# A change to a kernel

A Trainium2 kernel in Tile. Each change is traced through the code before it is run; then its result is given, and at the end why.

## The inputs

From the reference program:

~~~python
D_MODEL = 2048
BATCH = 1
SEQ = 512
DEPTH = 1
DEC_BATCH = 8
DEC_SEQ = 8
PAST_LEN = 1024
PAGE_SIZE = 128
N_RET_HEADS = 8
RET_DK = 128
RET_DV = 128
RET_CHUNK = 128
ROPE_BASE = 10000.0
N_DIFF_HEADS = 8
DIFF_D = 64
DIFF_DV = 2 * DIFF_D
Q_BLOCK = 128
N_BUCKETS = 32
MAX_EXACT = N_BUCKETS // 2
MAX_DISTANCE = 128
N_MEM = 256
N_XHEADS = 4
X_HEAD_DIM = 128
D_FF = -(-8 * D_MODEL // (3 * 256)) * 256
RMS_EPS = 1e-6
RET_W = N_RET_HEADS * RET_DV
DIFF_W = N_DIFF_HEADS * DIFF_DV
MIX_WIDTH = RET_W + DIFF_W
IN_COLS = (N_RET_HEADS * RET_DK, N_RET_HEADS * RET_DK, RET_W, RET_W,
           N_DIFF_HEADS * 2 * DIFF_D, N_DIFF_HEADS * 2 * DIFF_D, DIFF_W)
D_IN = sum(IN_COLS)
IN_SPLITS = tuple(int(v) for v in np.cumsum(IN_COLS)[:-1])
kernel_name = 'hymba_retention_diffattn_decoder_step'
~~~

The reference program's inputs, by name, type and shape:

~~~text
x_prompt: float32 [1, 512, 2048]
x_sample: float32 [8, 8, 2048]
cache_k: float32 [1, 80, 128, 8, 128]
cache_v: float32 [1, 80, 128, 8, 128]
state_ret: float32 [1, 8, 8, 128, 128]
cache_mem_k: float32 [1, 8, 256, 4, 128]
cache_mem_v: float32 [1, 8, 256, 4, 128]
page_table: int32 [8, 8]
mem_prompt: float32 [1, 256, 2048]
rel_bias: float32 [32, 8]
norm_pre_mix: float32 [1, 2048]
norm_post_mix: float32 [1, 2048]
norm_pre_x: float32 [1, 2048]
norm_post_x: float32 [1, 2048]
norm_pre_ffn: float32 [1, 2048]
norm_post_ffn: float32 [1, 2048]
norm_mem: float32 [1, 2048]
w_in: float32 [1, 2048, 7168]
w_out: float32 [1, 2048, 2048]
ret_gn: float32 [1, 1024]
diff_gn: float32 [1, 1024]
lam_q1: float32 [1, 64]
lam_k1: float32 [1, 64]
lam_q2: float32 [1, 64]
lam_k2: float32 [1, 64]
w_xq: float32 [1, 2048, 512]
w_xk: float32 [1, 2048, 512]
w_xv: float32 [1, 2048, 512]
w_xo: float32 [1, 512, 2048]
w_gate: float32 [1, 2048, 5632]
w_up: float32 [1, 2048, 5632]
w_down: float32 [1, 5632, 2048]
~~~

## The kernel

This version passes the check below. Parts that the changes do not touch are left out, as marked.

~~~python
import math
from contextlib import ExitStack
from types import SimpleNamespace
import numpy as np
import concourse.bacc as bacc
import concourse.bass as bass
import concourse.tile as tile
from concourse import mybir
from concourse._compat import with_exitstack
from concourse.bass_utils import run_bass_kernel_spmd
from concourse.masks import make_identity
F32 = mybir.dt.float32
# ... lines 13 to 19 left out
DRAM = bass.MemoryType.DRAM
P = 128
D = 2048
KT = D // P
TP, NB, TS = 512, 8, 8
NS = NB * TS
T = TP + NS
HN = T // 2
# ... lines 28 to 32 left out
DFF = 5632
FT = DFF // P
NFC = 5
# ... lines 36 to 39 left out
GPM, GQM, GPX, GQX, GPF, GQF, GMEM, GRET, GDIF = 0, 16, 32, 48, 64, 80, 96, 112, 120
@with_exitstack
def step_kernel(ctx: ExitStack, tc: tile.TileContext, a: dict, o: dict):
    nc = tc.nc
    V, S, G, TE, SY = nc.vector, nc.scalar, nc.gpsimd, nc.tensor, nc.sync
    def act(out, in_, func, **kw):
        S.activation(out, in_, func, **kw)
    cp = ctx.enter_context(tc.tile_pool(name="cp", bufs=1))
    wp = ctx.enter_context(tc.tile_pool(name="wp", bufs=2))
    tg = ctx.enter_context(tc.tile_pool(name="tg", bufs=5))
    ap_ = ctx.enter_context(tc.tile_pool(name="acts", bufs=1))
    dp = ctx.enter_context(tc.tile_pool(name="dp", bufs=1, space=DRAM))
    ident = cp.tile([P, P], F32, name="ident")
    make_identity(nc, ident)
    ones = cp.tile([P, P], F32, name="ones")
    G.memset(ones, 1.0)
    epst = cp.tile([P, 1], F32, name="epst")
    G.memset(epst, EPS)
    gains = cp.tile([P, 128], F32, name="gains")
    SY.dma_start(gains, a["gains"])
# ... lines 60 to 66 stand in the diff
        return tg.tile([P, T], F32, tag="t576", name=name)
    def halves(t):
        return t.rearrange("p (h n) -> p h n", h=2)
    def wraw(src, name, n=1024):
        raw = wp.tile([P, 1024], F32, tag="wraw", name=f"wr_{name}", bufs=3)
        SY.dma_start(raw[:, :n], src.rearrange("p a b -> p (a b)") if len(src.shape) == 3 else src)
        return raw[:, :n]
    def wsplit(raw, name, n=1024):
        hi = wp.tile([P, 1024], F32R, tag="whi", name=f"wh_{name}")[:, :n]
        act(hi, raw, AF.Copy)
        lo = wp.tile([P, 1024], F32R, tag="wlo", name=f"wl_{name}")[:, :n]
        V.tensor_tensor(lo, raw, hi.bitcast(F32), ALU.subtract)
        r = "p (k c) -> p k c"
        return hi.rearrange(r, c=P), lo.rearrange(r, c=P)
    def wload(src, name, n=1024):
        return wsplit(wraw(src, name, n), name, n)
    def split(hi, lo, src, gain=None):
        if gain is None:
            act(hi, src, AF.Copy)
            V.tensor_tensor(lo, src, hi.bitcast(F32), ALU.subtract)
        else:
            act(hi, src, AF.Copy, scale=gain)
            V.scalar_tensor_tensor(lo, src, gain, hi.bitcast(F32), ALU.mult, ALU.subtract)
    def xhalves(hi, lo):
        return (hi[:, :HN], lo[:, :HN]), (hi[:, HN:], lo[:, HN:])
    def mm3(outs, w, x, start, stop):
        whi, wlo = w
        for i, (ws, xi) in enumerate(((whi, 0), (whi, 1), (wlo, 0))):
            for po, h in outs:
                TE.matmul(po, ws, x[h][xi], start=start and i == 0, stop=stop and i == 2)
    def dpair(name):
        t = pd.tile([P, 2, 512], F32, tag="d", name=name)
        outs = [(t[:, 0, :HN], 0), (t[:, 1, :HN], 1)]
        return outs, [(t[:, :, :HN], halves)]
    def apair(name, bk=None):
        t0, t1 = (bk or bank)(name + "a"), (bk or bank)(name + "b")
        outs = [(t0[:, :HN], 0), (t1[:, :HN], 1)]
        return outs, [(t0[:, :HN], lambda t: t[:, :HN]), (t1[:, :HN], lambda t: t[:, HN:T])]
    def gemm_block(src, xs, evac, name, order=None):
        nk = len(xs)
        order = list(range(nk)) if order is None else order
        outs, parts = dpair(name)
        ws = None
        for i in range(nk):
            if i % 8 == 0:
                ws = wload(src[order[i] // 8], f"{name}_{i}")
            k = order[i]
            mm3(outs, (ws[0][:, k % 8, :], ws[1][:, k % 8, :]), xs[k], i == 0, i == nk - 1)
        evac(parts)
    def gemm_group(src, xs, evacs, name, order, prep, prs=None, pre=None, raw=None):
        nb = len(evacs)
        if prs is None:
            prs = [dpair(f"{name}_{j}") if j < 2 else apair(f"{name}_{j}") for j in range(nb)]
        for c in range(KT // 2):
            ws = wload(src[c], f"{name}_{c}", nb * 2 * P)
            for i in (2 * c, 2 * c + 1):
                if prep is not None:
                    prep(order[i])
            for i in (2 * c, 2 * c + 1):
                k = order[i]
                for j in range(nb):
                    wi = 2 * j + i - 2 * c
                    mm3(prs[j][0], (ws[0][:, wi, :], ws[1][:, wi, :]), xs[k], i == 0, i == KT - 1)
        if raw is not None:
            for j in range(nb):
                raw_evac(raw[j], prs[j][1])
        if pre is not None:
            pre()
        for j in range(nb):
            evacs[j](prs[j][1] if raw is None else None)
    def raw_evac(dst, parts, eng=0):
        for i, (ps, vw) in enumerate(parts):
            if i % 2 < eng:
                V.tensor_copy(vw(dst), ps)
            else:
                act(vw(dst), ps, AF.Copy)
    def bcast_rstd(accs, out, n, width, tag, bk=None, dve=True):
        accs = accs if isinstance(accs, list) else [accs]
        bk = bk or bank
        cw = next(c for c in (128, 96, 64) if width % c == 0)
        nch = width // cw
        pr = bk(f"{tag}_pr")
        for i in range(nch):
            for j, acc in enumerate(accs):
# ... lines 151 to 167 left out
        else:
            for i in range(nch):
                act(out[:cw, i * cw : (i + 1) * cw], ident[:cw, :cw], AF.Copy, scale=r[:cw, i : i + 1])
        nh = (width + 511) // 512
        w = width // nh
        pbs = [bk(f"{tag}_ps{i}") for i in range(nh)]
        for i in range(nh):
            TE.matmul(pbs[i][:, :w], ones[:cw], out[:cw, i * w : (i + 1) * w], start=True, stop=True)
        for i in range(nh):
# ... lines 177 to 179 left out
            else:
                act(o_, pbs[i][:, :w], AF.Copy)
    SL = [f"ac{i}" for i in range(32)] + [f"sx{i}" for i in range(24)]
    spool = {}
    def slot(i, name, dtype=F32):
        pool = ap_ if i < 32 else spool["s2"]
        return pool.tile([P, T], dtype, tag=SL[i], name=name)
    acts = [None] * KT
    def new_act(k, nm):
        hi, lo = slot(k, f"{nm}h{k}", F32R), slot(16 + k, f"{nm}l{k}", F32R)
        acts[k] = xhalves(hi, lo)
        return hi, lo
    NAT = list(range(KT))
# ... lines 193 to 197 left out
    def hl(t):
        return t[:, :HN], t[:, HN:]
    def strassen_env(fp, fbank):
        ops = [[None] * 8 for _ in range(7)]
        hx = [None] * KT
        xgs = [None] * KT
        wturn = [0]
        def w2(name):
            return fp.tile([P, 1024], F32, tag="wraw2", name=name, bufs=3)
        def mkpair(oh, ol, st, src, e0, e1):
            hi = slot(opslot(oh, st), f"oph{oh}_{st}", F32R)
            lo = slot(opslot(ol, st), f"opl{ol}_{st}", F32R)
            split(hi, lo, src)
            p = xhalves(hi, lo)
            ops[e0][st], ops[e1][st] = p
            return p
        def put_x(k, y, gain):
            st = k % 8
            xg = slot(opslot(OBH if k < 8 else OBL, st), f"xg{k}")
            act(xg, y, AF.Copy, scale=gain)
            xgs[k] = xg
            if k < 8:
                p0 = hl(slot(opslot(O11, st), f"op11_{st}", F32R))
                split(p0[0], p0[1], xg[:, :HN])
                ops[O11][st] = p0
                p1 = hl(fp.tile([P, T], F32R, tag="b12", name=f"b12_{st}", bufs=2))
                split(p1[0], p1[1], xg[:, HN:])
# ... lines 225 to 227 left out
        def build_t(st):
            b11, b12 = xgs[st][:, :HN], xgs[st][:, HN:]
            b21, b22 = xgs[st + 8][:, :HN], xgs[st + 8][:, HN:]
            ta = fp.tile([P, T], F32, tag="tt", name=f"ta{st}", bufs=2)
            tb = fp.tile([P, T], F32, tag="tt", name=f"tb{st}", bufs=2)
            V.tensor_tensor(ta[:, :HN], b12, b11, ALU.subtract)
            V.tensor_tensor(ta[:, HN:], b22, ta[:, :HN], ALU.subtract)
            V.tensor_tensor(tb[:, :HN], b22, b12, ALU.subtract)
            V.tensor_tensor(tb[:, HN:], b21, ta[:, HN:], ALU.subtract)
            mkpair(OAH, OAL, st, ta, OT1, OT2)
            mkpair(OBH, OBL, st, tb, OT3, OT4)
        def wsplit3(raw, name):
            i = wturn[0] % 3
            wturn[0] += 1
            if i < 2:
                return wsplit(raw, name)
            hi = fp.tile([P, 1024], F32R, tag="whi3", name=f"wh_{name}")
            act(hi, raw, AF.Copy)
            lo = fp.tile([P, 1024], F32R, tag="wlo3", name=f"wl_{name}")
            V.tensor_tensor(lo, raw, hi.bitcast(F32), ALU.subtract)
            r = "p (k c) -> p k c"
            return hi.rearrange(r, c=P), lo.rearrange(r, c=P)
        def strassen(b0, b1, nm):
            def raw2(name, src=None):
                t = w2(f"w2_{name}")
                if src is not None:
                    SY.dma_start(t, src.rearrange("p a b -> p (a b)"))
                return t
            X, Y, Z = fbank(f"X{nm}"), fbank(f"Y{nm}"), fbank(f"Z{nm}")
            def prod(bk, w, op, first):
                for st in range(8):
                    for i, (wx, xi) in enumerate(((0, 0), (0, 1), (1, 0))):
                        TE.matmul(
                            bk[:, :HN],
                            w[wx][:, st, :],
                            ops[op][st][xi],
                            start=first and st == 0 and i == 0,
                            stop=st == 7 and i == 2,
                            skip_group_check=True,
                        )
            def ctmp(name):
                return fp.tile([P, HN], F32, tag="ctmp", name=f"{name}{nm}", bufs=4)
            a11 = wraw(b0[0], f"a11{nm}")
            prod(X, wsplit3(a11, f"p1{nm}"), O11, True)
            p1 = ctmp("p1")
            act(p1, X[:, :HN], AF.Copy)
            yield None
            t0, t1 = t576(f"c0{nm}"), t576(f"c1{nm}")
            a21 = raw2(f"a21{nm}", b1[0])
            a22 = wraw(b1[1], f"a22{nm}")
            s1 = raw2(f"s1{nm}")
            V.tensor_tensor(s1, a21, a22, ALU.add)
            V.tensor_tensor(a21, a11, a21, ALU.subtract)
            V.tensor_tensor(a11, s1, a11, ALU.subtract)
            prod(Y, wsplit3(a11, f"p6{nm}"), OT2, True)
            u2 = ctmp("u2")
            V.tensor_tensor(u2, Y[:, :HN], p1, ALU.add)
            a12 = raw2(f"a12{nm}", b0[1])
            prod(X, wsplit3(a12, f"p2{nm}"), O21, False)
            act(t0[:, :HN], X[:, :HN], AF.Copy)
            V.tensor_tensor(a12, a12, a11, ALU.subtract)
            prod(Y, wsplit3(a21, f"p7{nm}"), OT3, False)
            u3 = ctmp("u3")
            V.tensor_tensor(u3, Y[:, :HN], p1, ALU.add)
            prod(Z, wsplit3(s1, f"p5{nm}"), OT1, True)
            V.tensor_tensor(t1[:, HN:], Z[:, :HN], u3, ALU.add)
            prod(Y, wsplit3(a22, f"p4{nm}"), OT4, False)
            V.tensor_tensor(t1[:, :HN], Y[:, :HN], p1, ALU.add)
            prod(Z, wsplit3(a12, f"p3{nm}"), O22, False)
            V.tensor_tensor(t0[:, HN:], Z[:, :HN], u2, ALU.add)
            yield t0, t1
        return SimpleNamespace(ops=ops, hx=hx, w2=w2, put_x=put_x, build_t=build_t, strassen=strassen)
    with ExitStack() as pha:
        cA = pha.enter_context(tc.tile_pool(name="cA", bufs=1))
        rstd = cA.tile([P, T], F32, name="rstd")
        qd = dp.tile([8, P, T], F32, name="qd")
        gd = dp.tile([8, P, T], F32, name="gd")
        rawd = dp.tile([7, P, T], F32, name="rawd")
        kdec = cA.tile([P, 16], F32, name="kdec")
        kvd = dp.tile([NS, 8, 2 * P], F32, name="kvd")
# ... lines 308 to 315 left out
        def prep_x(k):
            xk = t576(f"x{k}")
# ... lines 318 to 321 left out
            else:
                act(xk, xk, AF.Square)
                G.tensor_tensor(acc, acc, xk, ALU.add)
        inr = [t576(f"inr{j}") for j in range(4)]
        gemm_group(
# ... lines 327 to 332 left out
            prs=[apair(f"in{j}", fb1) for j in range(4)],
            raw=inr,
        )
        for i in range(3):
            S.dma_start(rawd[i], inr[i])
        for st in range(8):
# ... lines 339 to 349 left out
        V.tensor_tensor(ncoef[:, 1:2], lame[:, 1:2], lame[:, 0:1], ALU.subtract)
        V.tensor_scalar(ncoef[:, 1:2], ncoef[:, 1:2], -LAM_INIT, None, ALU.add)
        dgn = cA.tile([P, 8], F32, name="dgn")
        V.tensor_scalar(dgn, gains[:, GDIF : GDIF + 8], 1.0 - LAM_INIT, None, ALU.mult)
        pti = e1.w2("pti")[:, :64].bitcast(I32)
        SY.dma_start(pti, a["page_table"].to_broadcast([P, NB * NPG]))
        ptf = e1.w2("ptf")[:, :64]
# ... lines 357 to 362 left out
        V.tensor_scalar(idx, ptf, float(P), iof, ALU.mult, ALU.add)
# ... lines 364 to 366 left out
        ohp = e1.w2("ohp")[:33, :BW]
        SY.dma_start(ohp, a["oh_p"])
        biasd = [dp.tile([P, BW], F32, name=f"biasd{h}") for h in range(8)]
        br8d = dp.tile([8, BW], F32, name="br8d")
        def prep_bias():
            row = e1.w2("brow")[:8, :BW]
# ... lines 373 to 375 left out
            act(row[:, :512], p0[:8], AF.Copy)
            act(row[:, 512:], p1[:8, : BW - 512], AF.Copy)
# ... lines 378 to 386 left out
        selp = e1.w2("selp")[:, :128]
        SY.dma_start(selp, a["selp"])
        selc = cA.tile([P, 64], F32, name="selc")
        V.scalar_tensor_tensor(selc, selp[:, 64:128], ncoef[:, 1:2], selp[:, 0:64], ALU.mult, ALU.add)
        SY.dma_start(kdec, a["kdec"])
        RAW = {0: 0, 8: 1, 16: 2, 4: 3, 5: 4, 6: 5, 7: 6}
        def gate_out(h, t):
            V.tensor_tensor(t, t, rstd, ALU.mult)
            act(t, t, AF.Silu)
            S.dma_start(gd[h], t)
        def fin_in(b, t):
            h = b % 8
            if b >= 48 or 40 <= b < 48:
                V.tensor_tensor(t, t, rstd, ALU.mult)
                S.dma_start(o["vT" if b >= 48 else "kT"][h], t)
            elif b >= 32:
                V.scalar_tensor_tensor(t, t, 0.125, rstd, ALU.mult, ALU.mult)
                S.dma_start(qd[h], t)
            elif b >= 24:
                gate_out(h, t)
            else:
                S.dma_start(rawd[RAW[b]], t)
        units = [(32 + h, 40 + h) for h in range(8)] + [(48 + 2 * i, 49 + 2 * i) for i in range(4)]
        units += [(25, 26), (27, 28), (4, 5), (6, 7)]
        for n, (b0, b1) in enumerate(units):
            steps = e1.strassen(a["w_in"][b0], a["w_in"][b1], f"in{n}")
            next(steps)
# ... lines 414 to 416 left out
            ts = next(steps)
            if n == 1:
                prep_bias()
            for b, t in zip((b0, b1), ts):
                fin_in(b, t)
        ph1.close()
        pda = pha.enter_context(tc.tile_pool(name="pda", bufs=3, space=PSUM))
# ... lines 424 to 430 left out
        def half_block(src, xs, evac, name, order=NAT):
            ps = [None, None]
            ws = []
            for c in range(2):
                ws = wload(src[order[8 * c] // 8], f"{name}_{c}")
                for h in range(2):
                    if c == 0:
                        ps[h] = pda.tile([P, 512], F32, tag="d", name=f"{name}_{h}")
                    for i in range(8):
                        k = order[8 * c + i]
                        w = (ws[0][:, k % 8, :], ws[1][:, k % 8, :])
                        mm3([(ps[h][:, :HN], h)], w, xs[k], c == 0 and i == 0, c == 1 and i == 7)
            evac([(ps[0][:, :HN], lambda t: t[:, :HN]), (ps[1][:, :HN], lambda t: t[:, HN:T])])
# ... lines 444 to 454 left out
        for st in range(8):
            t = t576(f"xh{st}")
            SY.dma_start(t[:, :HN], a["xT"][st][:, HN:])
            p1 = hl(slot(opslot(OAH, st), f"xh{st}", F32R))
            split(p1[0], p1[1], t[:, :HN], gains[:, GPM + st : GPM + st + 1])
            acts[st] = (e1.ops[O11][st], p1)
# ... lines 461 to 465 left out
        def evac_mul(dst, parts, src):
            for ps, vw in parts:
                V.tensor_tensor(vw(dst), ps, vw(src), ALU.mult)
# ... lines 469 to 479 left out
        def load_bias(h):
            tb = t512(f"tb{h}")
            d = biasd[h]
            SY.dma_start(tb, bass.AP(tensor=d.tensor, offset=d.offset + 127, ap=[[BW - 1, P], [1, 512]]))
            return tb
# ... lines 485 to 514 left out
        def to_cols(on, nm, bk=None):
# ... lines 516 to 525 left out
        def diff_prompt(h):
# ... lines 527 to 531 left out
            tb = load_bias(h)
# ... lines 533 to 539 left out
            for qb in range(4):
# ... lines 541 to 543 left out
                for m in range(2):
                    ps = bank_a(f"s{h}_{qb}_{m}")
# ... lines 546 to 585 left out
        def sample_unit(b):
# ... lines 587 to 592 left out
            for e in range(2):
                src = qts[:, e::2, 8 * b : 8 * b + 8]
# ... lines 595 to 598 left out
            for c in range(2):
                ps = sbank(f"s{nm}_{c}")
                for c2 in range(4):
                    kc = kv_load(a["ck"], b * NPG + 4 * c + c2, f"k{nm}_{c}_{c2}")
                    for e in range(2):
                        for hp in range(4):
                            h = 2 * hp + e
                            TE.matmul(
# ... lines 607 to 611 left out
                                skip_group_check=True,
# ... lines 613 to 617 left out
            ps = sbank(f"sn{nm}")
            for e in range(2):
                for hp in range(4):
                    h = 2 * hp + e
                    TE.matmul(
# ... lines 623 to 627 left out
                        skip_group_check=True,
# ... lines 629 to 654 left out
            def ov(i, w, vals):
                for hp in range(4):
                    c0 = i * 64 + hp * 16
                    TE.matmul(
# ... lines 659 to 663 left out
                        skip_group_check=True,
# ... lines 665 to 715 left out
        def ret_dense(h):
# ... lines 717 to 728 left out
            block(16 + h, lambda parts: evac_mul(v, parts, rstd), f"rv{h}")
            return q, k, v
        def ret_head(h, q, k, v):
# ... lines 732 to 743 left out
            act(vn, pv, AF.Copy)
# ... lines 745 to 752 left out
            S.dma_start(kvd[:, h, :], kvs)
# ... lines 754 to 770 left out
            qd = t576(f"qd{h}")
# ... lines 772 to 784 left out
            for i in range(1, 4):
                V.scalar_tensor_tensor(
# ... lines 787 to 791 left out
                    ALU.add,
                )
            S.dma_start(o["retp"][h], st[:, 3 * P :])
# ... lines 795 to 808 left out
            om = t576(f"rom{h}")
            act(om[:, :TP], pt, AF.Copy, scale=gcol)
            pos = rbank(f"ros{h}")
            for g in range(2):
                pg = pos[:, g * P : (g + 1) * P]
                TE.matmul(
# ... lines 815 to 819 left out
                    skip_group_check=True,
                )
                for j in range(4):
                    c0 = TP + 8 * (4 * g + j) - 24
                    TE.matmul(
# ... lines 825 to 829 left out
                        skip_group_check=True,
# ... lines 831 to 847 left out
            act(
                om[:, TP:].rearrange("p (b t) -> p b t", b=NB),
                pt2[:, : 2 * P].rearrange("p (b c) -> p b c", b=NB)[:, :, 24:32],
                AF.Copy,
# ... lines 852 to 854 left out
        def ret_gate(h, om):
            gt = t576(f"rg{h}")
            if h < NGA:
                SY.dma_start(gt, gd[h])
            else:
                def ev(parts):
                    evac_mul(gt, parts, rstd)
                    act(gt, gt, AF.Silu)
                half_block(a["w_in"][24 + h], acts, ev, f"rg{h}")
                if h < 7:
                    om = t576(f"rol{h}")
                    SY.dma_start(om, omd[h - NGA])
            V.tensor_tensor(gt, gt, om, ALU.mult)
            if h == 7:
                hi, lo = new_act(7, "mx")
                split(hi, lo, gt)
            else:
                S.dma_start(mixd[h], gt)
        prep_ret()
        for h in range(8):
# ... lines 875 to 883 left out
            elif h < 7:
                S.dma_start(omd[h - NGA], om)
# ... lines 886 to 888 left out
    pd = pctx.enter_context(tc.tile_pool(name="pd", bufs=2, space=PSUM))
    pa = pctx.enter_context(tc.tile_pool(name="pa", bufs=3, space=PSUM))
    pu_ = pctx.enter_context(tc.tile_pool(name="pu", bufs=1, space=PSUM))
# ... lines 892 to 897 left out
    def prep_mix(k):
        if k == 7:
            return
        m = t576(f"mx{k}")
        SY.dma_start(m, mixd[k])
        hi, lo = new_act(k, "mx")
        split(hi, lo, m)
    def post_evac(dst, acc, g0):
        def mk(j):
            def f(parts):
                y = dst(j)
                sq = acc if j == 0 else t576(f"psq{g0}_{j}")
                for ps, vw in parts:
                    act(vw(sq), ps, AF.Square)
                for ps, vw in parts:
                    act(vw(y), ps, AF.Copy, scale=gains[:, g0 + j : g0 + j + 1])
                if j > 0:
                    (V if j == KT - 1 else G).tensor_tensor(acc, acc, sq, ALU.add)
# ... lines 916 to 920 left out
    xr = [yp.tile([P, T], F32, tag=f"xr{k}", name=f"xr{k}") for k in range(KT)]
# ... lines 922 to 927 left out
    def prep_mem():
        for k in range(KT):
            mt = t576(f"mt{k}")
            SY.dma_start(mt[:, :NMEM], a["memT"][k])
            mhl = mp.tile([P, 2, NMEM], F32R, name=f"mhl{k}")
            split(mhl[:, 0, :], mhl[:, 1, :], mt[:, :NMEM], gains[:, GMEM + k : GMEM + k + 1])
            mact.append(((mhl[:, 0, :], mhl[:, 1, :]),))
            if k == 0:
                act(macc, mt[:, :NMEM], AF.Square)
            else:
                act(mt[:, NMEM : 2 * NMEM], mt[:, :NMEM], AF.Square)
                G.tensor_tensor(macc, macc, mt[:, NMEM : 2 * NMEM], ALU.add)
    mkT, mvn = [], []
    def mem_block(j):
        po = pd.tile([P, 2, 512], F32, tag="d", name=f"mem{j}")[:, 0, :NMEM]
        for kh in range(2):
            ws = wload(a["w_mem"][j, kh], f"mem{j}_{kh}")
            for k8 in range(8):
                k = kh * 8 + k8
                mm3([(po, 0)], (ws[0][:, k8, :], ws[1][:, k8, :]), mact[k], k == 0, k == KT - 1)
        t = m0p.tile([P, NMEM], F32, tag=f"mk{j}" if j < 4 else "mvt", name=f"mkv{j}")
        V.tensor_tensor(t, po, mrs, ALU.mult)
        S.dma_start(o["memT"][j], t)
        if j < 4:
            mkT.append(t)
        else:
# ... lines 954 to 957 left out
            act(vn, pv[:, :NMEM], AF.Copy)
            mvn.append(vn)
    for j in range(2, KT):
# ... lines 961 to 967 left out
    def add_dram(y, src, direct):
        if direct:
            t = t576("xk")
            SY.dma_start(t, src)
            V.tensor_tensor(y, y, t, ALU.add)
        else:
            G.dma_start(y, src, accum_op=ALU.add)
    def prep_b1(k):
        ym = xr[k]
        y = t576(f"ym{k}")
        V.tensor_tensor(y, ym, rsb, ALU.mult)
        add_dram(y, a["xT"][k], k < 2)
        hi, lo = new_act(k, "h2")
        split(hi, lo, y, gains[:, GPX + k : GPX + k + 1])
        S.dma_start(x1d[k], y)
        if k == 0:
            act(acc2, y, AF.Square)
        else:
            act(ym, y, AF.Square)
            G.tensor_tensor(acc2, acc2, ym, ALU.add)
# ... lines 988 to 993 left out
    xprs = [dpair("xq_0"), dpair("xq_1"), apair("xq_2")]
    xprs.append(
        (
            [(a0[:, :HN], 0), (u0[:, :HN], 1)],
            [(a0[:, :HN], lambda t: t[:, :HN]), (u0[:, :HN], lambda t: t[:, HN:T])],
        )
    )
    for h in range(XH):
        xq[h] = t576(f"xq{h}")
# ... lines 1003 to 1007 left out
    gemm_group(
# ... lines 1009 to 1016 left out
        raw=xq,
# ... lines 1018 to 1021 left out
    def cl(name):
        i = cti[0] % KT
        cti[0] += 1
        return yp.tile([P, T], F32, tag=f"xr{i}", name=name)[:, :512]
    def ct(name):
        i = ctl[cti[1] % len(ctl)]
        cti[1] += 1
        return slot(i, name)[:, :512]
    def rt(name):
        i = rul[cti[2] % len(rul)]
        cti[2] += 1
        return slot(i, name)[:, :512]
    def load_kvs(i, sl):
        t = slot(sl, f"kvs{i}_{sl}")[:NS, :512].rearrange("p (h c) -> p h c", h=2)
# ... lines 1036 to 1040 left out
    def state_update(i, s0, vbd, kv, pu):
# ... lines 1042 to 1050 left out
        V.scalar_tensor_tensor(s0, s0, (1.0 - 2.0 ** (-5.0 - h)) ** 8, pu, ALU.mult, ALU.add)
        S.dma_start(o["rets"][h][:, 4 * c : 4 * c + 4, :].rearrange("p b v -> p (b v)"), s0)
    NBF = 12
    sui = iter(range(16))
    def fill(n):
        for _ in range(n):
            i = next(sui)
            pu = pd.tile([P, 2, 512], F32, tag="d", name=f"ru{i}")[:, 0, :]
            state_update(i, rt(f"s0_{i}"), rt(f"vbd{i}")[:NS], kvs[i // 4], pu)
    oact, oxs = [], []
    for h in range(XH):
        hi = slot(opslot(h, 4), f"oh{h}", F32R)
        lo = slot(opslot(h, 5), f"ol{h}", F32R)
        oact.append((hi, lo))
        oxs.append(xhalves(hi, lo))
# ... lines 1066 to 1069 left out
    def softmax_rows(ps, pr, n, nm):
        nmx, sm = small2(f"m{nm}", n), small2(f"z{nm}", n)
        V.tensor_reduce(nmx, ps, AX.X, ALU.max, negate=True)
        V.tensor_scalar(nmx, nmx, SC, None, ALU.mult)
        for j in range(n):
            act(pr[j], ps[:, j, :], AF.Exp, scale=SC, bias=nmx[:, j : j + 1], accum_out=sm[:, j : j + 1])
        V.reciprocal(sm, sm)
        return sm
    def cross_sample(b0):
        nm = f"s{b0}"
        kcs, vcs = [], []
        for j in range(2):
            kk, vv = [], []
            for i in range(2):
                t = cl(f"xkc{b0 + j}_{i}")
                SY.dma_start(t, a["cmk"][b0 + j, i])
                kk.append(t)
            for i in range(2):
                t = cl(f"xvc{b0 + j}_{i}")
                SY.dma_start(t, a["cmv"][b0 + j, i])
                vv.append(t)
            kcs.append(kk)
            vcs.append(vv)
        ps = pu_.tile([P, 512], F32, tag="u", name=f"xss{b0}")
        for j in range(2):
            for hh in range(XH):
                TE.matmul(
                    ps[32 * hh : 32 * hh + 32, j * NMEM : (j + 1) * NMEM],
                    xqs[:, hh, 8 * (b0 + j) : 8 * (b0 + j) + 32],
# ... lines 1099 to 1102 left out
        psv = ps.rearrange("p (j k) -> p j k", j=2)
        pr = ct(f"yp{b0}")
# ... lines 1105 to 1107 left out
        pt = bank(f"yt{b0}")
        for i in range(4):
            TE.transpose(pt[:, i * P : (i + 1) * P], pr[:, i * P : (i + 1) * P], ident)
        ptb = ct(f"ypt{b0}")
        act(ptb, pt, AF.Copy)
        po = bank(f"yo{b0}")
# ... lines 1114 to 1124 left out
        ob = ct(f"yob{b0}")[:, : 2 * P]
        V.tensor_copy(ob, po[:, : 2 * P])
        pt2 = bank(f"yt2{b0}")
        for j in range(2):
            TE.transpose(pt2[:, j * P : (j + 1) * P], ob[:, j * P : (j + 1) * P], ident)
        V.tensor_copy(
            xos[:, :, 8 * b0 : 8 * b0 + 16].rearrange("p h (j t) -> p j h t", j=2),
            pt2[:, : 2 * P].rearrange("p (j h t) -> p j h t", j=2, h=XH)[:, :, :, 0:8],
        )
    def cross_prompt(h):
        ps = pd.tile([P, 2, 512], F32, tag="d", name=f"xs{h}")
        for qb in range(4):
            TE.matmul(
                ps[:, qb // 2, (qb % 2) * NMEM : (qb % 2 + 1) * NMEM],
# ... lines 1139 to 1143 left out
        psv = ps.rearrange("p a (b k) -> p (a b) k", b=2)
        prs = [ct(f"xp{h}_{i}") for i in range(2)]
        sm = softmax_rows(psv, [prs[j // 2][:, (j % 2) * NMEM : (j % 2 + 1) * NMEM] for j in range(4)], 4, f"p{h}")
        pt = [bank(f"xt{h}_{k}") for k in range(2)]
        for i in range(2):
            prv = prs[i].rearrange("p (j k) -> p j k", j=2)
            V.tensor_tensor(
                prv, prv, sm[:, 2 * i : 2 * i + 2].unsqueeze(2).to_broadcast([P, 2, NMEM]), ALU.mult
            )
            for j in range(2):
                for k in range(2):
                    qb = 2 * i + j
                    TE.transpose(
                        pt[k][:, qb * P : (qb + 1) * P], prs[i][:, j * NMEM + k * P : j * NMEM + (k + 1) * P], ident
                    )
        pts = [ct(f"xpt{h}_{k}") for k in range(2)]
        act(pts[0], pt[0], AF.Copy)
        V.tensor_copy(pts[1], pt[1])
        po = bank(f"xo{h}")
        for k in range(2):
            TE.matmul(po, mvn[h][:, k * P : (k + 1) * P], pts[k], start=k == 0, stop=k == 1)
        split(oact[h][0][:, :TP], oact[h][1][:, :TP], po)
# ... lines 1166 to 1175 stand in the diff
    fill(4)
    cross_prompt(2)
    mem_block(7)
    cross_prompt(3)
    fill(4)
    dsq = m0p.tile([P, 1], F32, name="dsq")
    act(dsq, epst, AF.Sqrt)
    for h in range(XH):
        split(oact[h][0][:, TP:], oact[h][1][:, TP:], xos[:, h, :])
    yctx.close()
    m0.close()
    spool["s2"] = ctx.enter_context(tc.tile_pool(name="s2", bufs=1))
    fp = ctx.enter_context(tc.tile_pool(name="fp", bufs=1))
    acc3 = fp.tile([P, T], F32, name="acc3")
    acc4 = fp.tile([P, T], F32, name="acc4")
    rsf = fp.tile([P, T], F32, name="rsf")
    def w2(name):
        return fp.tile([P, 1024], F32, tag="wraw2", name=name, bufs=3)
    yslot = {}
    free = [opslot(op, 7) for op in range(7)] + [opslot(op, 6) for op in range(7)]
    for st in range(6, -1, -1):
        for k in (st, st + 8):
            yslot[k] = free.pop(0)
    yx = [None] * KT
    def ydst(j):
        yx[j] = slot(yslot[j], f"yx{j}") if j in yslot else w2(f"yx{j}")[:, :T]
        return yx[j]
    mk = post_evac(ydst, acc3, GQX)
    for j in range(KT):
        outs, parts = dpair(f"xo_{j}")
        if j % 2 == 0:
            ws = wload(a["w_xo"][j // 2], f"xo{j}")
        for k in range(XH):
            i = (j % 2) * 4 + k
            mm3(outs, (ws[0][:, i, :], ws[1][:, i, :]), oxs[k], k == 0, k == XH - 1)
        mk(j)(parts)
    pctx.close()
    pf = ctx.enter_context(tc.tile_pool(name="pf", bufs=8, space=PSUM))
    def fbank(name):
        return pf.tile([P, 512], F32, tag="f", name=name)
    kvs = {i: load_kvs(i, opslot(OAH, 1 + i - NBF // 4)) for i in range(NBF // 4, 4)}
    vsl = [opslot(OAH, 3), opslot(OAL, 0)]
    def fill2(n):
        for _ in range(n):
            i = next(sui)
            s0 = slot(opslot(OAL, 1 + (i - NBF) % 5), f"s0_{i}")[:, :512]
            state_update(i, s0, slot(vsl[i % 2], f"vbd{i}")[:NS, :512], kvs[i // 4], fbank(f"ru{i}"))
    fill2(1)
    def rbk(name):
        t = fbank(name)
        if name.endswith("_pr"):
            fill2(1)
        return t
    bcast_rstd(acc3, rsf, D, T, "rsb2", rbk)
    fill2(16 - NBF - 2)
    e2 = strassen_env(fp, fbank)
    def prep_b2(k):
        ym = yx[k]
        y = t576(f"ym2_{k}")
        V.tensor_tensor(y, ym, rsf, ALU.mult)
        add_dram(y, x1d[k], k in (0, 8))
        e2.put_x(k, y, gains[:, GPF + k : GPF + k + 1])
        S.dma_start(x2d[k], y)
        if k == 0:
            act(acc4, y, AF.Square)
# ... lines 1241 to 1247 stand in the diff
        def f(_):
            V.tensor_tensor(gut[2 * i], gut[2 * i], rsf, ALU.mult)
            act(gut[2 * i], gut[2 * i], AF.Silu)
        return f
    def ev_up(i):
        def f(_):
# ... lines 1254 to 1260 stand in the diff
        e2.hx,
        [lambda _: None] * 4,
        "gu",
        SO,
        prep_b2,
        prs=g4,
        raw=gut,
    )
    for st in range(8):
        e2.build_t(st)
    for p in range(1, FT // 2):
        b0, b1 = 2 * p, 2 * p + 1
        steps = e2.strassen(a["w_gate"][b0], a["w_gate"][b1], f"g{p}")
        next(steps)
        if p == 1:
# ... lines 1276 to 1281 stand in the diff
            act(t, t, AF.Silu)
        steps = e2.strassen(a["w_up"][b0], a["w_up"][b1], f"u{p}")
        next(steps)
        us = next(steps)
# ... lines 1286 to 1336 stand in the diff
        raw = wraw(a["w_down_l"][l], f"dl{l}")
        r = "p (k c) -> p k c"
        if l in (4, 5, 6):
            out = []
            for jj in range(2):
                hi = slot(next(held), f"wh_dl{l}_{jj}", F32R)[:, :512]
                lo = slot(next(held), f"wl_dl{l}_{jj}", F32R)[:, :512]
                split(hi, lo, raw[:, jj * 512 : (jj + 1) * 512])
                out.append((hi.rearrange(r, c=P), lo.rearrange(r, c=P)))
            return out
        if l == 0:
            hi, lo = w2r("wh_dl0"), w2r("wl_dl0")
        elif l == 1:
            hi, lo = w2r("wh_dl1"), fp.tile([P, 1024], F32R, tag="wlo3", name="wl_dl1")
        elif l == 7:
            hi = fp.tile([P, 1024], F32R, tag="whi3", name="wh_dl7")
            lo = None
        else:
            hi = wp.tile([P, 1024], F32R, tag="whi", name=f"wh_dl{l}")
            lo = wp.tile([P, 1024], F32R, tag="wlo", name=f"wl_dl{l}")
        act(hi, raw, AF.Copy)
        hv = hi.rearrange(r, c=P)
        out = []
        for jj in range(2):
            js = slice(jj * 512, (jj + 1) * 512)
            lj = slot(next(held), f"wl_dl{l}_{jj}", F32R)[:, :512] if lo is None else lo[:, js]
            if lo is None:
                V.tensor_tensor(lj, raw[:, js], hi[:, js].bitcast(F32), ALU.subtract)
            out.append((hv[:, 4 * jj : 4 * jj + 4, :], lj.rearrange(r, c=P)))
        if lo is not None:
            V.tensor_tensor(lo, raw, hi.bitcast(F32), ALU.subtract)
        return out
    def final_norm(h):
        hs = cols[h]
        n = hs.stop - hs.start
        bcast_rstd([accy[:, hs], accb[:, hs]], rsy[:, hs], D, n, f"rsy{h}", fbank)
        for k in range(KT):
            y = ys[k][:, hs]
            V.scalar_tensor_tensor(y, y, gains[:, GQF + k : GQF + k + 1], rsy[:, hs], ALU.mult, ALU.mult)
            (V if k % 4 == 3 else G).tensor_tensor(y, y, x2[k][:, hs], ALU.add)
            (SY if k % 2 else S).dma_start(o["yT"][k][:, hs], y)
    wl = []
    for h in range(2):
        hs = cols[h]
        n = hs.stop - hs.start
        for j in range(KT):
# ... lines 1383 to 1386 left out
            pb = fbank(f"dl{h}_{j}")
            for i in range(4):
                x = ((fs[i][0][:, hs], fs[i][1][:, hs]),)
                mm3([(pb[:, :n], 0)], (wl[j][0][:, i, :], wl[j][1][:, i, :]), x, i == 0, i == 3)
            V.tensor_tensor(ys[j][:, hs], ys[j][:, hs], pb[:, :n], ALU.add)
            ac = accy if j % 2 == 0 else accb
            if j < 2:
                act(ac[:, hs], ys[j][:, hs], AF.Square)
            else:
                sq = t576(f"ysq{h}_{j}")[:, :n]
                act(sq, ys[j][:, hs], AF.Square)
                (V if j % 2 == 0 or j > 11 else G).tensor_tensor(ac[:, hs], ac[:, hs], sq, ALU.add)
    final_norm(1)
def _consts():
# ... lines 1401 to 1441 left out
    c["oh_s"] = ohs.reshape(2, 128, 520)
# ... lines 1443 to 1446 left out
    c["msel"] = ms.reshape(128, 2, 16)
# ... lines 1448 to 1458 left out
def _wblocks(w, rows=8):
    k, n = w.shape
    return np.ascontiguousarray(
        w.reshape(k // (rows * P), rows, P, n // P, P).transpose(3, 0, 2, 1, 4)
    )
def _wgroup(ws, order):
    w = np.stack([v.reshape(KT, P, P)[order] for v in ws])
    nb = len(ws)
    return np.ascontiguousarray(
        w.reshape(nb, KT // 2, 2, P, P).transpose(1, 3, 0, 2, 4).reshape(KT // 2, P, nb * 2, P)
    )
def kernel(**inp):
# ... lines 1471 to 1473 left out
    x = np.concatenate([n["x_prompt"][0], n["x_sample"].reshape(NS, D)], 0)
    A["xT"] = np.ascontiguousarray(x.T.reshape(KT, P, T))
    A["memT"] = np.ascontiguousarray(n["mem_prompt"][0].T.reshape(KT, P, NMEM))
    cols = []
    for nm in ("norm_pre_mix", "norm_post_mix", "norm_pre_x", "norm_post_x", "norm_pre_ffn", "norm_post_ffn", "norm_mem"):
        cols.append(n[nm][0].reshape(KT, P).T)
    cols.append(n["ret_gn"][0].reshape(8, P).T)
    cols.append(n["diff_gn"][0].reshape(8, P).T)
    A["gains"] = np.ascontiguousarray(np.concatenate(cols, 1))
    A["lam"] = np.ascontiguousarray(np.stack([n[k][0] for k in ("lam_q1", "lam_q2", "lam_k1", "lam_k2")], 1))
    A["page_table"] = np.ascontiguousarray(n["page_table"].reshape(1, NB * NPG))
# ... lines 1485 to 1488 left out
    pc[:2048] = (np.arange(16)[:, None] * 128 + perm[None, :]).reshape(-1)
    w = w[:, pc]
    A["w_in"] = _wblocks(w)
    nat = list(range(KT))
    so = [k for s in range(8) for k in (s, s + 8)]
    A["w_in_g"] = _wgroup([w[:, j * P : (j + 1) * P] for j in (0, 8, 16, 24)], so)
    wo = n["w_out"][0]
    A["w_out_g"] = _wgroup([wo[:, j * P : (j + 1) * P] for j in range(2)], nat[8:] + nat[:8])
    wq = n["w_xq"][0]
    A["w_xq_g"] = _wgroup([wq[:, j * P : (j + 1) * P] for j in range(4)], nat)
    wg, wu = n["w_gate"][0], n["w_up"][0]
    A["w_gu_g"] = _wgroup(
        [wg[:, :P], wu[:, :P], wg[:, P : 2 * P], wu[:, P : 2 * P]], so
    )
    A["w_out"] = _wblocks(n["w_out"][0])
    A["w_mem"] = _wblocks(np.concatenate([n["w_xk"][0], n["w_xv"][0]], 1))
    A["w_gate"] = _wblocks(n["w_gate"][0])
    A["w_up"] = _wblocks(n["w_up"][0])
    A["w_xo"] = np.ascontiguousarray(
        n["w_xo"][0].reshape(4, P, 8, 2, P).transpose(2, 1, 3, 0, 4).reshape(8, P, 8, P)
# ... lines 1509 to 1515 stand in the diff
    )
    A["ck"] = np.ascontiguousarray(n["cache_k"][0].transpose(0, 3, 2, 1)).reshape(NPHYS * P, 1024)
    A["cv"] = np.ascontiguousarray(n["cache_v"][0]).reshape(NPHYS * P, 1024)
    A["state"] = np.ascontiguousarray(n["state_ret"][0][:, :, perm, :].transpose(1, 2, 0, 3))
    A["cmk"] = np.ascontiguousarray(
        n["cache_mem_k"][0].reshape(NB, NMEM, 2, 2, P).transpose(0, 2, 4, 3, 1).reshape(NB, 2, P, 512)
    )
    A["cmv"] = np.ascontiguousarray(n["cache_mem_v"][0].reshape(NB, 2, P, XH * P))
    A.update(_consts())
    outs = {
        "yT": (KT, P, T),
        "kT": (8, P, T),
        "vT": (8, P, T),
        "retp": (8, P, P),
        "rets": (8, P, NB, P),
        "memT": (8, P, NMEM),
    }
    nc = bacc.Bacc("TRN2", target_bir_lowering=False, num_devices=1)
    aps = {k: nc.dram_tensor(k, v.shape, mybir.dt.from_np(v.dtype), kind="ExternalInput").ap() for k, v in A.items()}
    ops = {k: nc.dram_tensor("o_" + k, s, F32, kind="ExternalOutput").ap() for k, s in outs.items()}
    with tile.TileContext(nc, schedule_with_timeline_sim=True) as tc:
        step_kernel(tc, aps, ops)
    res = run_bass_kernel_spmd(nc, [A], core_ids=[0]).results[0]
    R = {k: np.asarray(res["o_" + k]) for k in outs}
    y = R["yT"].reshape(D, T).T
# ... lines 1541 to 1547 left out
    return (
        ac(y[:TP])[None],
        ac(y[TP:]).reshape(NB, TS, D),
# ... lines 1551 to 1555 left out
        ac(kt[TP:]).reshape(1, NB, TS, 8, P),
        ac(vt[TP:]).reshape(1, NB, TS, 8, P),
        ac(rs)[None],
    )
~~~

## The check

Each version is built for the chip and then run in the instruction-level simulator with its race detector on. The run must end, and the outputs must be finite and agree with the reference within bounds. A version can fail by a data race, a semaphore race, a deadlock, NaN or inf, wrong values, a read of memory that it has not written, or a refusal by the build. The simulator fills memory that was never written with NaN and refuses most reads of bytes that still belong to an earlier tile. Tile gives a tile its slot at its first write; tiles of one tag take their slots in the order in which the code first writes them, while other ready work may be reordered; a deadlock over slots is found when the kernel is built.

## Change 1, to the kernel above

~~~diff
--- before.py
+++ after.py
@@ -60,7 +60,8 @@
     mixd = dp.tile([KT, P, T], F32, name="mixd")
     x1d = dp.tile([KT, P, T], F32, name="x1d")
     x2d = dp.tile([KT, P, T], F32, name="x2d")
-    fd = dp.tile([FT, P, T], F32, name="fd")
+    fd = dp.tile([FT - 8 * NFC, P, T], F32, name="fd")
+    fo = dp.tile([NFC, 4, 7, P, T], F32, name="fo")
     def bank(name):
         return pa.tile([P, 512], F32, tag="a", name=name)
     def t576(name):
@@ -1166,10 +1167,11 @@
     cross_sample(0)
     cross_sample(2)
     mem_block(4)
-    fill(4)
+    fill(2)
     mem_block(5)
     cross_prompt(0)
     cross_sample(4)
+    fill(2)
     cross_prompt(1)
     cross_sample(6)
     mem_block(6)
@@ -1241,7 +1243,32 @@
         else:
             act(ym, y, AF.Square)
             G.tensor_tensor(acc4, acc4, ym, ALU.add)
-    gt = {}
+    def store_ops(p, f0, f1):
+        c, st = divmod(p, 4)
+        if c == NFC:
+            S.dma_start(fd[2 * st], f0)
+            S.dma_start(fd[2 * st + 1], f1)
+            return
+        def stage(name):
+            return fp.tile([P, T], F32R, tag="b12", name=f"{name}_{p}", bufs=2)
+        b11, b12, b21, b22 = f0[:, :HN], f0[:, HN:], f1[:, :HN], f1[:, HN:]
+        ta = fp.tile([P, T], F32, tag="tt", name=f"fta{p}", bufs=2)
+        tb = fp.tile([P, T], F32, tag="tt", name=f"ftb{p}", bufs=2)
+        V.tensor_tensor(ta[:, :HN], b12, b11, ALU.subtract)
+        V.tensor_tensor(ta[:, HN:], b22, ta[:, :HN], ALU.subtract)
+        V.tensor_tensor(tb[:, :HN], b22, b12, ALU.subtract)
+        V.tensor_tensor(tb[:, HN:], b21, ta[:, HN:], ALU.subtract)
+        t = stage("s11")
+        split(t[:, :HN], t[:, HN:], b11)
+        S.dma_start(fo[c, st, 0], t.bitcast(F32))
+        for e, src in ((1, f1), (3, ta), (5, tb)):
+            hi, lo = stage(f"sh{e}"), stage(f"sl{e}")
+            split(hi, lo, src)
+            for i, x in enumerate((hi, lo)):
+                S.dma_start(
+                    fo[c, st, e : e + 2, :, i * HN : (i + 1) * HN].rearrange("e p n -> p e n"),
+                    x.bitcast(F32).rearrange("p (e n) -> p e n", e=2),
+                )
     g4 = [apair(f"gu{j}", fbank) for j in range(4)]
     gut = [t576(f"gu{j}") for j in range(4)]
     def ev_gate(i):
@@ -1254,7 +1281,6 @@
             u = gut[2 * i + 1]
             V.tensor_tensor(u, u, rsf, ALU.mult)
             V.tensor_tensor(u, u, gut[2 * i], ALU.mult)
-            S.dma_start(fd[i], u)
         return f
     gemm_group(
         a["w_gu_g"],
@@ -1276,6 +1302,7 @@
             bcast_rstd(acc4, rsf, D, T, "rsf", fbank, dve=False)
             for ev in (ev_gate(0), ev_up(0), ev_gate(1), ev_up(1)):
                 ev(None)
+            store_ops(0, gut[1], gut[3])
         gs = next(steps)
         for t in gs:
             V.tensor_tensor(t, t, rsf, ALU.mult)
@@ -1286,51 +1313,128 @@
         for i in range(2):
             V.tensor_tensor(us[i], us[i], rsf, ALU.mult)
             V.tensor_tensor(us[i], us[i], gs[i], ALU.mult)
-            S.dma_start(fd[b0 + i], us[i])
+        store_ops(p, us[0], us[1])
     ORD = [O11, OAH, OAL, OBH, OBL, O2H, O2L]
     sfree = [opslot(op, st) for op in ORD for st in range(8)]
-    fsl = [sfree[:16], sfree[16:32]]
-    ysl = sfree[40:56]
-    wsl = sfree[:40]
-    accy = acc3
-    def load_f(c, n):
-        fs = []
-        for i in range(n):
-            t = t576(f"f{c}_{i}")
-            SY.dma_start(t, fd[c * 8 + i])
-            hi = slot(fsl[c % 2][2 * i], f"fh{c}_{i}", F32R)
-            lo = slot(fsl[c % 2][2 * i + 1], f"fl{c}_{i}", F32R)
-            split(hi, lo, t)
-            fs.append((hi, lo))
-        return fs
-    ys = [None] * KT
+    ea = sfree[:28]
+    eb = sfree[37:56] + ea[19:28]
+    ysl = sfree[28:37]
+    FOP = (0, 1, 4, 3, 5, 2, 6)
+    def load_ops(c):
+        sl = (ea, eb)[c % 2]
+        ops = {}
+        for i, e in enumerate(FOP):
+            ops[e] = []
+            for st in range(4):
+                t = slot(sl[4 * i + st], f"fo{c}_{e}_{st}", F32R)
+                SY.dma_start(t.bitcast(F32), fo[c, st, e])
+                ops[e].append(hl(t))
+        return ops
+    def yhalves():
+        for sl in ysl:
+            yield slot(sl, "ysl")
+        for tag, n, dt in (("b12", 2, F32R), ("tt", 2, F32)):
+            for _ in range(n):
+                t = fp.tile([P, T], dt, tag=tag, name=f"ys{tag}", bufs=2)
+                yield t.bitcast(F32) if dt == F32R else t
+        for t in (acc3, acc4, rsf):
+            yield t
+    turn = [0]
+    wtags = [(wp, "whi", 2), (wp, "wlo", 2), (fp, "whi3", 1)]
+    wtags += [(wp, "whi", 2), (wp, "wlo", 2), (fp, "wlo3", 1)]
+    def whl(raw, name, sl=None):
+        if sl is not None:
+            hi, lo = (slot(next(sl), f"wd{x}_{name}", F32R)[:, :512] for x in "hl")
+            split(hi, lo, raw)
+            return tuple(x.rearrange("p (k c) -> p k c", c=P) for x in (hi, lo))
+        pool, tag, bufs = wtags[turn[0] % 6]
+        turn[0] += 1
+        t = pool.tile([P, 1024], F32R, tag=tag, name=f"wd_{name}", bufs=bufs)
+        split(t[:, :512], t[:, 512:], raw)
+        v = t.rearrange("p (x k c) -> p x k c", x=2, c=P)
+        return v[:, 0], v[:, 1]
+    ysg = yhalves()
+    ys = []
+    def yq(j, h):
+        return ys[j][:, h * HN : (h + 1) * HN]
+    def down_unit(c, p, ops, sl=None):
+        nm = f"{c}_{p}"
+        j0, j1 = 2 * p, 2 * p + 1
+        if sl is None:
+            A0 = wraw(a["w_down"][c, j0], f"d0{nm}")
+            A1 = w2(f"d1{nm}")
+            SY.dma_start(A1, a["w_down"][c, j1].rearrange("p a b -> p (a b)"))
+            s1 = w2(f"ds{nm}")[:, :512]
+            a11, a12, a21, a22 = A0[:, :512], A0[:, 512:], A1[:, :512], A1[:, 512:]
+        else:
+            s1, *raws = (slot(next(sl), f"dr{i}{nm}")[:, :512] for i in range(5))
+            for i, t in enumerate(raws):
+                src = a["w_down"][c, (j0, j1)[i // 2]][:, 4 * (i % 2) : 4 * (i % 2) + 4, :]
+                SY.dma_start(t, src.rearrange("p a b -> p (a b)"))
+            a11, a12, a21, a22 = raws
+        def wx(raw, i):
+            return whl(raw, f"{i}{nm}", sl)
+        X, Y, Z = (fbank(f"d{n}{nm}") for n in "XYZ")
+        seen = set()
+        def add(j, h, ps):
+            if c == 0 and (j, h) not in seen:
+                seen.add((j, h))
+                act(yq(j, h), ps[:, :HN], AF.Copy)
+            else:
+                V.tensor_tensor(yq(j, h), yq(j, h), ps[:, :HN], ALU.add)
+        def prod(bk, w, e, start):
+            for st in range(4):
+                for i, (wi, xi) in enumerate(((0, 0), (0, 1), (1, 0))):
+                    TE.matmul(
+                        bk[:, :HN],
+                        w[wi][:, st, :],
+                        ops[e][st][xi],
+                        start=start and st == 0 and i == 0,
+                        stop=st == 3 and i == 2,
+                        skip_group_check=True,
+                    )
+        prod(X, wx(a11, 1), 0, True)
+        add(j0, 0, X)
+        prod(Y, wx(a12, 2), 1, True)
+        add(j0, 0, Y)
+        V.tensor_tensor(s1, a21, a22, ALU.add)
+        V.tensor_tensor(a21, a11, a21, ALU.subtract)
+        V.tensor_tensor(a11, s1, a11, ALU.subtract)
+        prod(X, wx(a11, 6), 4, False)
+        add(j0, 1, X)
+        V.tensor_tensor(a12, a12, a11, ALU.subtract)
+        prod(Z, wx(s1, 5), 3, True)
+        add(j1, 1, Z)
+        prod(X, wx(a21, 7), 5, False)
+        add(j1, 1, X)
+        prod(Z, wx(a12, 3), 2, False)
+        add(j0, 1, Z)
+        prod(X, wx(a22, 4), 6, False)
+        add(j1, 0, X)
     x2 = []
     for c in range(NFC):
-        fs = [xhalves(*f) for f in load_f(c, 8)]
-        for j in range(KT):
-            if c == NFC - 1 and j >= 2 and j % 2 == 0:
-                for k in range(j - 2, KT if j == 14 else j):
-                    t = slot(sfree[24 + k], f"x2_{k}")
+        ops = load_ops(c)
+        for p in range(8):
+            if c == 0:
+                ys += [next(ysg), next(ysg)]
+            down_unit(c, p, ops, iter(eb[:19]) if (c, p) == (0, 2) else None)
+            if c == NFC - 1:
+                for k in (2 * p, 2 * p + 1):
+                    t = slot((sfree[45:56] + ea[0:5])[k], f"x2_{k}")
                     SY.dma_start(t, x2d[k])
                     x2.append(t)
-            ws = wload(a["w_down"][c, j], f"dn{c}_{j}")
-            outs, parts = apair(f"dn{c}_{j}", fbank)
-            for i in range(8):
-                mm3(outs, (ws[0][:, i, :], ws[1][:, i, :]), fs[i], i == 0, i == 7)
-            if c == 0:
-                ys[j] = slot(ysl[j], f"ys{j}")
-            for ps, vw in parts:
-                if c == 0:
-                    act(vw(ys[j]), ps, AF.Copy)
-                else:
-                    V.tensor_tensor(vw(ys[j]), vw(ys[j]), ps, ALU.add)
-    c = NFC
-    fs = load_f(c, 4)
-    rsy = acc4
-    accb = rsf
+    fs = []
+    for i in range(FT - 8 * NFC):
+        t = t576(f"f{i}")
+        SY.dma_start(t, fd[i])
+        hi = slot(sfree[37 + 2 * i], f"fh{i}", F32R)
+        lo = slot(sfree[38 + 2 * i], f"fl{i}", F32R)
+        split(hi, lo, t)
+        fs.append((hi, lo))
+    accy, accb, rsy = (slot(ea[5 + i], f"fin{i}") for i in range(3))
     SPL = 320
     cols = [slice(0, SPL), slice(SPL, T)]
-    held = iter(sfree[:16])
+    held = iter(ea[8:24])
     def w2r(name):
         return fp.tile([P, 1024], F32R, tag="wraw2", name=name, bufs=3)
     def last_w(l):
@@ -1509,7 +1613,7 @@
     )
     wd = n["w_down"][0].reshape(FT, P, KT, P)
     A["w_down"] = np.ascontiguousarray(
-        wd[: 8 * NFC].reshape(NFC, 8, P, KT, P).transpose(0, 3, 2, 1, 4)
+        wd[: 8 * NFC].reshape(NFC, 4, 2, P, KT, P).transpose(0, 4, 3, 2, 1, 5).reshape(NFC, KT, P, 8, P)
     )
     A["w_down_l"] = np.ascontiguousarray(
         wd[8 * NFC :].reshape(4, P, 8, 2, P).transpose(2, 1, 3, 0, 4).reshape(8, P, 1024)
~~~

### Trace

1. Diff, in order.
 - DRAM tiles: `fd` shrinks to `FT - 8 * NFC` = 44 - 40 = 4 blocks; new `fo` is [5, 4, 7, 128, 576].
 - `fill(4)` becomes two `fill(2)` around `cross_sample(4)`.
 - `store_ops` is new: tags `b12` (bufs 2) and `tt` (bufs 2), DMAs on S into `fo` or `fd`.
 - `S.dma_start(fd[i], u)` is dropped from `ev_up`; `store_ops(0, gut[1], gut[3])` is added, and `store_ops(p, us[0], us[1])` replaces the loop store.
 - The down projection becomes seven products per pair of output blocks: new slot lists `ea`, `eb`, `ysl`, banks X, Y, Z, weight tags in rotation.
 - `x2`, `fs`, `accy`, `accb`, `rsy` and `held` get new slots.
 - The host order of `w_down` changes.

2. Fill counts. `fill` must draw NBF = 12 from `sui` before `fill2`. The printed calls were 4+4+4 and are now 2+2+4+4 = 12. The order of i and of the `rt` rotation is unchanged, and each PSUM `d` tile is taken and consumed inside one call. The lines that build `kvs` are left out, but the moved calls run later, not earlier.

3. `store_ops` indices. Does p reach every place? p = 0 comes from `gut`; the loop gives p = 1..21. p=0: c=0, st=0. p=10: c=2, st=2. p=19: c=4, st=3. p=20: c=5=NFC, writes `fd[0]`, `fd[1]`; p=21 writes `fd[2]`, `fd[3]`. The bounds fit exactly.

4. Layout of `fo`. `split(t[:, :HN], t[:, HN:], b11)` makes plane 0 = [hi | lo]. For e=1, `hi` is [P, 576], halves b21, b22; the DMA with i=0 puts its halves in columns 0..287 of planes 1 and 2, and `lo` with i=1 goes to columns 288..575. Both sides are [p, 2, 288]. Every plane is therefore [hi | lo], which `hl(t)` reads back. Planes: 0 b11, 1 b21, 2 b22, 3 T1, 4 T2, 5 T3, 6 T4 = b21 - T2. All seven are filled for each (c, st).

5. Can two `b12` slots carry seven tiles per call? Sequence: s11, sh1, sl1, sh3, sl3, sh5, sl5. sl1 takes s11's slot after its DMA; sh1 stays for the subtraction. sh3 needs sh1's release, which needs the lo subtraction and sh1's DMA, both earlier in the code. At most a hi/lo pair is live, and nothing earlier waits on a later tile. `tt` is the same: ta, tb, then the next call's pair. The older users of both tags (`put_x`, `build_t`) come earlier; the three lines after `put_x`'s split are left out, but `b12` with two buffers was already recycled through eight st.

6. `t576` has five slots. At p=1 `gut` holds four; `next(steps)` yields before t0, t1 are written, and `store_ops(0, ...)` reads `gut[1]`, `gut[3]` into `fp` tiles before them. No new holder of `t576` appears. For p>1, gs and us are four, released by earlier code.

7. Is the algebra right? A0 holds a11, a12; A1 holds a21, a22. Host: `transpose(0, 4, 3, 2, 1, 5)` of (c, s, parity, p, j, n) gives (c, j, p, parity, s, n), so columns 0..511 are even f blocks 8c+2s and 512..1023 the odd ones, matching f0/f1 of p = 4c+st.
 S1=a21+a22, S3=a11-a21 (in a21), S2=S1-a11 (in a11), S4=a12-S2 (in a12). Each overwrite follows the split for products 1 and 2, and a21's overwrite follows s1.
 C11 gets X=P1, then Y=P2. X accumulates P6 (plane 4) and goes to C12. Z=P5 goes to C22. X adds P7 and goes to C22: P1+P6+P7+P5. Z adds P3 (b22) and goes to C12: P1+P6+P5+P3. X adds a22·(b21-T2) and goes to C21. All four are the Winograd sums.

8. PSUM. X's later products have `start=False`. The Trainium skill's PSUM page says a matmul without the first flag adds where the written bit is set; P1 set those columns, and each fbank tile has a bank of its own. Reads between groups are ordered by Tile's bank dependencies. `pf` has 8 bufs and a unit takes 3. `add` gives VectorE one PSUM input only.

9. First write of `ys`. For c=0, `seen` starts empty per unit: (j0,0), (j0,1), (j1,1), (j1,0) each get a Copy before any add. Only the first C11 contribution is the copy; P2 adds. `yhalves` yields 9+2+2+3 = 16 tiles. `acc3`, `acc4`, `rsf` come at j = 13, 14, 15, after the last use of `rsf` in gate/up; those are tracked write-after-read edges.

10. Slot lists. `ea` = 0..27, `ysl` = 28..36, `eb` = 37..55 plus ea[19:28] = 28 slots. Unit (0,2) draws 5 raws + 7·2 = 19 from `eb[:19]`, exactly. load_ops(1) follows in code. Its last nine tiles wait for c=0's ops in ea[19:28], whose readers all come earlier. load_ops(2): the same nine wait for c=1. c=4 uses `ea`.

11. Question: `x2` takes `(sfree[45:56] + ea[0:5])[k]`; k=11 is ea[0], while c=4's plane 0, st 0 sits there. x2_11 is written in code after p=5, but p=6 and p=7 still read that operand. Its DMA must wait for the release, which depends on all accessors including p=7. Do p=6 and p=7 need anything from x2_11? They need `wraw`/`wraw2` weight loads, banks and `ys`; none reads `x2`. A cycle exists only if SY's queue put x2_11 ahead of those loads. An instruction without its slot is not ready, and other ready work may pass it, so the loads for p=6, 7 go first. The same holds for k=12..15. No cycle follows from the printed lines. k=0..10 are eb[8:19], freed after c=3.

12. Tail. `fs` uses 37..44, clear of `x2` (45..55). accy, accb, rsy are ea[5..7]; `held` is ea[8:24], 16 slots, needing 3·4 + 2 = 14. `accy` and `accb` are first written by Square at j=0 and j=1 for each h. Fresh rsy: the printed `bcast_rstd` path writes the diagonal blocks before its matmul, then evacuates to `out`; `rstd` was equally fresh. Lines 1383 to 1386 are left out.

13. Weight tags: `whl` rotates six entries over whi, wlo, whi3, wlo3 with their old bufs and size, and each tile is consumed by the next product. `v[:, 0]` and `v[:, 1]` are [P, 4, 128], indexed st<4. A0 plus A1, s1 fit `wraw` 3 and `wraw2` 3.

14. Types. `SY.dma_start(t.bitcast(F32), fo[...])` copies F32 to F32, so no cast, which the DMA page would bind to GpSimd. The bits were already rounded by `split` through F32R tiles, so values are right. Whether the build objects to an F32R matmul operand written through an F32 view, the Trainium skill does not say. DRAM ordering between S stores and SY loads of `fo` is Tile's tracked dependency.

15. Weighing. Algebra, indices, slot counts and first writes all close. The riskiest new access is x2_11 into ea[0] while c=4 still reads it, closed because nothing in `down_unit` reads `x2`; the F32-view DMA into matmul operands is a smaller residue at the build. The forecast is a pass.

Verdict before the run: it passes the check (chance of passing: 77 in 100).

### Result

The version passed the check.

## Why change 1 passed

A near version was refused by the build:

~~~text
ValueError: only gpsimd can initiate dmas that cast (dtypes that differ, or float32r to float32r), but attempted to cast in_=AP(tensor=Tile(name='s11_0_16163', shape=VecI64([128, 576]), dtype=dt.float32r, base_partition=0, manual_sbuf_range=None, manual_base_name=None, donated_from=None), offset=0, ap=[[576, 128], [1, 576]], const_val=None, runtime_checks=(), dep_tracking_offset=None) to out=AP(tensor=Tile(name='fo_84', shape=VecI64([5, 4, 7, 128, 576]), dtype=dt.float32r, base_partition=0, manual_sbuf_range=None, manual_base_name=None, donated_from=None), offset=0, ap=[[576, 128], [1, 576]], const_val=None, runtime_checks=(), dep_tracking_offset=None)
[cut]
~~~

From that version to this one (the hunks that bear on the fault; 5 others are left out):

~~~diff
--- before.py
+++ after.py
@@ -62,5 +62,5 @@
     x2d = dp.tile([KT, P, T], F32, name="x2d")
     fd = dp.tile([FT - 8 * NFC, P, T], F32, name="fd")
-    fo = dp.tile([NFC, 4, 7, P, T], F32R, name="fo")
+    fo = dp.tile([NFC, 4, 7, P, T], F32, name="fo")
     def bank(name):
         return pa.tile([P, 512], F32, tag="a", name=name)
@@ -1261,5 +1261,5 @@
         t = stage("s11")
         split(t[:, :HN], t[:, HN:], b11)
-        S.dma_start(fo[c, st, 0], t)
+        S.dma_start(fo[c, st, 0], t.bitcast(F32))
         for e, src in ((1, f1), (3, ta), (5, tb)):
             hi, lo = stage(f"sh{e}"), stage(f"sl{e}")
@@ -1268,5 +1268,5 @@
                 S.dma_start(
                     fo[c, st, e : e + 2, :, i * HN : (i + 1) * HN].rearrange("e p n -> p e n"),
-                    x.rearrange("p (e n) -> p e n", e=2),
+                    x.bitcast(F32).rearrange("p (e n) -> p e n", e=2),
                 )
     g4 = [apair(f"gu{j}", fbank) for j in range(4)]
@@ -1328,5 +1328,5 @@
             for st in range(4):
                 t = slot(sl[4 * i + st], f"fo{c}_{e}_{st}", F32R)
-                SY.dma_start(t, fo[c, st, e])
+                SY.dma_start(t.bitcast(F32), fo[c, st, e])
                 ops[e].append(hl(t))
         return ops
~~~

The easiest place to break was carrying rounded float32r operands through DRAM on HWDGE queues. The code issues these copies from `S` and `SY`. The Trainium skill's DMA page gives dtype-casting DMAs to GpSimd alone and adds that a float32r source is read as float32, so a float32r destination always casts, even from float32r.

The near version had `fo` as `F32R` and `S.dma_start(fo[c, st, 0], t)`. The message names exactly that pair, `s11_0_16163` into `fo_84`, both `dt.float32r`. Skill page and message agree.

Here `fo` is `F32`, and the stores pass `t.bitcast(F32)` and `x.bitcast(F32).rearrange(...)`. The load writes `t.bitcast(F32)`. Each copy is float32 to float32, so no cast is asked for and the bits that `split` rounded arrive unchanged. The `F32R` load in the near version, `SY.dma_start(t, fo[c, st, e])`, would likely meet the same refusal; not run, since the build stopped at the store.

The rest holds by the code. All planes 0 to 6 are stored as [hi | lo] for 5 x 4 places, the X, Y, Z sums match, and `x2_11` waits only on readers that need nothing from `x2`.

On a chip. No chip run of this version is shown, and a pass in the simulator leaves that open.

The trace in hindsight. The forecast was right. Step 14 decided it: the F32 views on both sides mean no cast, the very point on which the near version was refused. Its open doubt, an `F32R` matmul operand written through an F32 view, is settled for the build and simulator by the pass only for the write made here, a DMA from the DRAM tile `fo`. Recounted: 2+2+4+4 = 12 fills, 28 slots in each list, 5 + 14 = 19 for unit (0,2), 9+2+2+3 = 16 `ys`, 14 of 16 `held`. Step 12 leaned on left-out lines: `final_norm` keeps `dve=True`, while the printed diagonal write stands under an `else` whose condition is not printed. Steps 2, 5 and 6 also passed near left-out lines.

To carry over. When rounded float32r tiles are spilled to DRAM and reloaded from the sync or scalar queue, check that both ends of every copy are viewed as float32; matching float32r on both sides still counts as a cast and belongs to GpSimd.
